# A change to a kernel

A Trainium2 kernel in Tile for eight cores. Each change is traced through the code before it is run; then its result is given, and at the end why.

## The inputs

From the reference program:

~~~python
D_MODEL = 1024
BATCH = 1
SEQ = 1024
DEPTH = 1
PLE_DIM = 256
BRANCH_WIDTH = D_MODEL // 2
N_BRANCH = 3
FOX_HEAD_DIM = 64
FOX_HEADS = BRANCH_WIDTH // FOX_HEAD_DIM
FOX_WIDTH = FOX_HEADS * FOX_HEAD_DIM
FOX_BLOCK = 128
SC_WIDTH = BRANCH_WIDTH
SC_KERNEL = 3
DN_HEAD_DIM = 128
DN_HEADS = BRANCH_WIDTH // DN_HEAD_DIM
DN_WIDTH = DN_HEADS * DN_HEAD_DIM
DN_CONV = 4
DN_CHUNK = 64
D_FF = 128 * ((8 * D_MODEL // 3 + 127) // 128)
FFN_CONV = 3
EPS = 1e-6
IN_SIZES = (3 * FOX_WIDTH, FOX_HEADS, 3 * SC_WIDTH, 3 * DN_WIDTH, DN_HEADS, DN_HEADS, DN_WIDTH, N_BRANCH * D_MODEL)
IN_WIDTH = sum(IN_SIZES)
kernel_name = 'hybrid_fox_shortconv_gdn_parallel_block'
~~~

The reference program's inputs, by name, type and shape, before any split over the cores:

~~~text
x: bfloat16 [1, 1024, 1024]
p: bfloat16 [1, 1, 1024, 256]
g_mix: bfloat16 [1, 1024]
w_in: bfloat16 [1, 1024, 8208]
b_fox_f: bfloat16 [1, 8]
fox_q_gain: bfloat16 [1, 64]
fox_k_gain: bfloat16 [1, 64]
sc_conv_w: bfloat16 [1, 3, 512]
dn_conv_w: bfloat16 [1, 4, 1536]
dn_a_log: bfloat16 [1, 4]
dn_dt_bias: bfloat16 [1, 4]
dn_norm_gain: bfloat16 [1, 128]
w_branch: bfloat16 [1, 3, 512, 1024]
w_o: bfloat16 [1, 1024, 1024]
g_ffn: bfloat16 [1, 1024]
w_up: bfloat16 [1, 1024, 5632]
ffn_conv_w: bfloat16 [1, 3, 5632]
w_down: bfloat16 [1, 2816, 1024]
g_ple: bfloat16 [1, 1024]
w_ple_gate: bfloat16 [1, 1024, 1024]
w_ple: bfloat16 [1, 256, 1024]
~~~

## The kernel

This version passes the check below. Parts that the changes do not touch are left out, as marked.

~~~python
import numpy as np
import ml_dtypes
from concourse import bass, mybir
from concourse.libnrt import PhysicalAddress, get_dma_mask_from_physical, logical_to_physical_core_id
F32 = mybir.dt.float32
F16 = mybir.dt.float16
BF = mybir.dt.bfloat16
ACT = mybir.ActivationFunctionType
OP = mybir.AluOpType
AX = mybir.AxisListType
GROUPS = [list(range(8))]
EPS = 1e-6
def input_shard_spec():
    return {"p": (None, None, ("core_a", "core_b", "hbm"), None)}
def _consts():
# ... lines 16 to 19 left out
    parts = dict(
        ident=(r == c) * 1.0,
# ... lines 22 to 24 left out
        ones=np.ones((128, 128)),
# ... lines 26 to 38 left out
def kernel(tc, ins, outs):
    nc = tc.nc
    V, S, G, T = nc.vector, nc.scalar, nc.gpsimd, nc.tensor
    x, w_in = ins["x"], ins["w_in"]
    pid = nc.partition_id()
    hd = pid // 2
    odd = pid % 2
    cnp, co = _consts()
    cten = nc.inline_tensor(cnp)
    mk = np.ones((8, 2), np.float32)
    mk[0] = 0.0
    mten = nc.inline_tensor(mk)
    from contextlib import ExitStack
    with ExitStack() as root:
        def pool(name, bufs=1, st=root, **kw):
            return st.enter_context(tc.tile_pool(name=name, bufs=bufs, **kw))
        cp = pool("consts")
        wb = pool("wB")
        ex = pool("exch")
        cst = cp.tile([128, cnp.shape[1]], BF, name="cst")
# ... lines 59 to 62 left out
        mhalf = cp.tile([128, 16], F32, name="mhalf")
        nc.vector.memset(mhalf[:], -0.5)
        def prsqrt(dst, src):
            G.tensor_tensor(out=dst, in0=src, in1=mhalf[:, 0:src.shape[-1]], op=OP.pow)
        def rsqrt(dst, src, eps, scale=1.0):
            i_ = min(range(4), key=lambda q: abs(epsn[q] - eps))
            S.activation(out=dst, in_=src, func=ACT.Ln, bias=epsv[0:src.shape[0], i_:i_ + 1], scale=scale)
            return S.activation(out=dst, in_=dst, func=ACT.Exp, scale=-0.5)
# ... lines 71 to 77 stand in the diff
        sm = pool("smalls")
        identf = sm.tile([128, 128], F32, name="identf")
        ident16 = sm.tile([128, 128], F16, name="ident16")
        trif = sm.tile([128, 128], F32, name="trif")
        onesf = sm.tile([128, 128], F32, name="onesf")
        gv = sm.tile([128, 24], F32, name="gv")
        fcw = sm.tile([128, 132], F32, name="fcw")
        msk = sm.tile([128, 2], F32, name="msk")
        x0T = sm.tile([128, 8, 130], BF, name="x0T")
        ple = sm.tile([128, 1024], F32, name="ple")
        gf32 = sm.tile([128, 8], F32, name="gf32")
        gp8 = sm.tile([128, 8], F32, name="gp8")
        stA = ExitStack()
        with stA:
            ap_ = pool("A", st=stA)
            Wc = ap_.tile([128, 8, 704], BF, name="Wc")
            Wn = ap_.tile([128, 8, 67], BF, name="Wn")
            Wg = ap_.tile([128, 8, 384], BF, name="Wg")
            hT = [ap_.tile([128, 8, 512], F16, name=f"hT{h}") for h in range(2)]
            PSUM = bass.MemoryType.PSUM
            psm = stA.enter_context(tc.tile_pool(name="psm", bufs=4, space=PSUM))
            psw = stA.enter_context(tc.tile_pool(name="psw", bufs=2, space=PSUM))
            psf = stA.enter_context(tc.tile_pool(name="psf", bufs=2, space=PSUM))
            def PM(shape=(128, 512), dt=F32, name="pm"):
                return psm.tile(list(shape), dt, name=name, tag="pm")
            def PF(shape=(128, 512), dt=F32, name="pf"):
                return psf.tile(list(shape), dt, name=name, tag="pf")
            def PW(shape=(128, 512), dt=F32, name="pw"):
                return psw.tile(list(shape), dt, name=name, tag="pw")
            iv = pool("iv", bufs=2, st=stA, reuse_waits="tile")
            we = pool("we", bufs=2, st=stA, reuse_waits="tile")
            smp = pool("smp", st=stA)
            dn = pool("dn", st=stA, reuse_waits="tile")
# ... lines 111 to 117 stand in the diff
            for i, n in enumerate(("g_mix", "g_ffn", "g_ple")):
                S.dma_start(out=rows[8 * i:8 * i + 8, :], in_=ins[n][0, :].rearrange("(k p) -> k p", p=128))
            dcw = smp.tile([128, 3, 4], BF, name="dcw")
            dw = ins["dn_conv_w"]
            G.dma_start(out=dcw[:, 1, :], in_=dw[0, :, bass.ds(512 + hd * 128, 128)].rearrange("k c -> c k"))
            G.dma_start(out=dcw[:, 0, :], in_=dw[0, :, bass.ds(hd * 128, 128)].rearrange("k c -> c k"))
            G.dma_start(out=dcw[64:128, 2, :], in_=dw[0, :, bass.ds(1024 + pid * 64, 64)].rearrange("k c -> c k"))
            bsc = smp.tile([128, 4], BF, name="bsc")
            G.dma_start(out=bsc[:, 0:1], in_=ins["b_fox_f"][0:1, bass.ds(pid, 1)].partition_broadcast(128))
            G.dma_start(out=bsc[:, 1:2], in_=ins["dn_dt_bias"][0:1, bass.ds(hd, 1)].partition_broadcast(128))
            G.dma_start(out=bsc[:, 2:3], in_=ins["dn_a_log"][0:1, bass.ds(hd, 1)].partition_broadcast(128))
# ... lines 129 to 132 left out
            def xload(t):
                xt = dn.tile([128, 1024], BF, name=f"xt{t}", tag=xtags[t])
# ... lines 135 to 141 left out
            wcol(Wn[:, :, 0:64], 1024 + pid * 64, 64)
            wcol(Wn[:, :, 64:65], 1536 + pid, 1)
# ... lines 144 to 146 left out
            wcol(Wc[:, :, 448:512], 4104 + pid * 64, 64)
            wcol(Wc[:, :, 384:448], 2056 + pid * 64, 64)
            wcol(Wc[:, :, 0:64], pid * 64, 64)
            wcol(Wc[:, :, 64:128], 512 + pid * 64, 64)
            wcol(Wc[:, :, 512:576], 2568 + pid * 64, 64)
            wcol(Wc[:, :, 576:640], 4624 + pid * 64, 64)
            scw = smp.tile([64, 3], BF, name="scw")
            nc.sync.dma_start(out=scw[:], in_=ins["sc_conv_w"][0, :, bass.ds(pid * 64, 64)].rearrange("k c -> c k"))
            qkg = smp.tile([128, 1], BF, name="qkg")
            nc.sync.dma_start(out=qkg[0:64, :], in_=ins["fox_q_gain"][0, :].rearrange("(c o) -> c o", o=1))
            nc.sync.dma_start(out=qkg[64:128, :], in_=ins["fox_k_gain"][0, :].rearrange("(c o) -> c o", o=1))
            dng = smp.tile([64, 1], BF, name="dng")
            nc.sync.dma_start(out=dng[:], in_=ins["dn_norm_gain"][0, bass.ds(odd * 64, 64)].rearrange("(c o) -> c o", o=1))
            wcol(Wc[:, :, 640:704], 1544 + pid * 64, 64)
            for n in range(3):
                wcol(Wg[:, :, n * 128:(n + 1) * 128], 5136 + n * 1024 + pid * 128, 128)
            D = nc.sync
            D.dma_start(out=msk[:], in_=mten[bass.ds(pid, 1), :].partition_broadcast(128))
            fcr = smp.tile([66, 2, 128], BF, name="fcr")
# ... lines 166 to 169 left out
            pown = smp.tile([128, 256], BF, name="pown")
            D.dma_start(out=pown[:], in_=ins["p"][0, 0, :, :])
            xown = smp.tile([128, 1024], BF, name="xown")
            D.dma_start(out=xown[:], in_=x[0, bass.ds(pid * 128, 128), :])
            xhal = smp.tile([2, 1024], BF, name="xhal")
            D.dma_start(out=xhal[:], in_=x[0, bass.ds(((pid + 7) % 8) * 128 + 126, 2), :])
            D.dma_start(out=Wple[:], in_=ins["w_ple"][0].rearrange("(k p) d -> p k d", p=128))
            for n in range(3):
                D.dma_start(out=Wbr[n][:], in_=ins["w_branch"][0, n, :, :].rearrange("(q b) d -> q b d", b=4))
# ... lines 179 to 181 left out
            man = ExitStack()
            man.enter_context(tc.manual_schedule(engines={ET.PE, ET.Activation, ET.DVE, ET.Pool}))
            HS = [slice(0, 512), slice(512, 1024)]
            def proj(W, c0, M, h, P):
                ps = P()
                for k in range(8):
                    T.matmul(out=ps[0:M, :], lhsT=W[:, k, c0:c0 + M], rhs=hT[h][:, k, :], start=k == 0, stop=k == 7)
                return ps
            def bch(a, n=128):
                return a.unsqueeze(2).to_broadcast([128, a.shape[1], n])
# ... lines 192 to 198 stand in the diff
            sgm = we.tile([64, 3, 64], F16, name="sgm", bufs=1)
            vaug = dn.tile([128, 8, 65], F16, name="vaug")
            lg = dn.tile([128, 3, 8], F32, name="lg")
            qa = dn.tile([98, 1024], F16, name="qa")
# ... lines 203 to 209 stand in the diff
            gmix32 = sm.tile([128, 8], F32, name="gmix32")
            sqt, sst, rrt, xht, ptt = [], [], [], [], []
            sst = [dn.tile([128, 1], F32, name=f"ss{t}") for t in range(8)]
            rrt = [dn.tile([128, 1], F32, name=f"rr{t}") for t in range(8)]
            for t in range(8):
                sq = dn.tile([128, 1024], BF, name=f"sq{t}", tag=("EG", "Em")[t % 2])
                S.activation(out=sq[:], in_=xts[t][:], func=ACT.Square, accum_out=sst[t][:])
            for t in range(8):
                G.tensor_scalar(out=sst[t][:], in0=sst[t][:], scalar1=1024 * EPS, scalar2=None, op0=OP.add)
                prsqrt(rrt[t][:], sst[t][:])
            def xscale(t):
                xh = dn.tile([128, 1024], F16, name=f"xh{t}", tag=("gz", "vnbx", "qn")[t % 3])
                xht.append(xh)
                if t in (5, 7):
                    S.activation(out=xh[:], in_=xts[t][:], func=ACT.Copy, scale=rrt[t][:])
                else:
                    V.tensor_scalar(out=xh[:], in0=xts[t][:], scalar1=rrt[t][:], scalar2=None, op0=OP.mult)
            def xtp(t):
                pt = PM((128, 8, 128), F16)
                for k in range(8):
                    T.transpose(out=pt[:, k, :], in_=xht[t][:, k * 128:(k + 1) * 128], identity=ident16[:])
                ptt.append(pt)
            def xev(t):
                V.tensor_tensor(out=hT[t // 4][:, :, t % 4 * 128:(t % 4 + 1) * 128], in0=ptt[t][:], in1=gmix32[:].unsqueeze(2).to_broadcast([128, 8, 128]), op=OP.mult)
            xscale(0)
            V.tensor_copy(out=gv[:], in_=pt[:])
# ... lines 236 to 244 left out
            for c in (1, 0, 2):
                for k in range(4):
                    if c < 2:
                        G.tensor_scalar(out=dgm[:, c * 4 + k, :], in0=ident16[:], scalar1=dcw[:, c, k:k + 1], scalar2=None, op0=OP.mult)
                    else:
                        G.tensor_scalar(out=dgm[64:128, c * 4 + k, 0:64], in0=ident16[64:128, 64:128], scalar1=dcw[64:128, c, k:k + 1], scalar2=None, op0=OP.mult)
                if c == 1:
                    G.memset(vaug[:], 1.0)
                    G.tensor_copy(out=trif[:], in_=C("tri"))
# ... lines 254 to 259 stand in the diff
            G.memset(ka[96:98, :], 256.0)
            def newpad():
                pad = we.tile([128, 1028], F16, name="pad", tag="h2", bufs=3)
                V.memset(pad[:, 0:3], 0.0)
                return pad
            def dnconv(pad, c, lo, hi, h, P):
                n = hi - lo
                pc = P()
# ... lines 268 to 270 left out
            def l2half(src, dst, h, P, eps):
                sqb = we.tile([128, 512], BF, name="sqb", tag="sqh", bufs=2)
# ... lines 273 to 275 left out
                for t in range(4):
                    T.matmul(out=ps[:, t:t + 1], lhsT=sqb[:, t * 128:(t + 1) * 128], rhs=C("ones", 1), start=True, stop=True)
                sr = dn.tile([128, 4], F32, name="sr", tag="sr", bufs=2)
                V.tensor_scalar(out=sr[:], in0=ps[:], scalar1=eps, scalar2=None, op0=OP.add)
                r16 = dn.tile([128, 4], F16, name="r16", tag="r16", bufs=2)
                prsqrt(r16[:], sr[:])
                yield
                pr = P()
                for t in range(4):
                    T.matmul(out=pr[:, t * 128:(t + 1) * 128], lhsT=r16[:, t:t + 1].to_broadcast([128, 128]), rhs=ident16[:], start=True, stop=True)
# ... lines 286 to 293 left out
            scp = we.tile([64, 1026], F16, name="scp", bufs=1)
            scs = we.tile([64, 1024], F16, name="scs", tag="f4", bufs=3)
            cvs = we.tile([64, 1024], F16, name="cvs", tag="f4", bufs=3)
            def tanhmul(dst, ps, lo, hi):
                th = we.tile([128, 512], F16, name="th", tag="th")
                S.activation(out=th[lo:hi, :], in_=ps[lo:hi, :], func=ACT.Tanh, scale=0.5)
                return lambda: V.scalar_tensor_tensor(out=dst, in0=th[lo:hi, :], scalar=1.0, in1=ps[lo:hi, :], op0=OP.add, op1=OP.mult)
# ... lines 301 to 308 left out
            def fillw():
                padq = newpad()
                for h in range(2):
                    pq = yield from pstep(Wc, 128, 128, h, PW)
                    yield
                    S.activation(out=padq[:, 3 + h * 512:515 + h * 512], in_=pq[:], func=ACT.Copy)
# ... lines 315 to 318 left out
                S.activation(out=padv[64:128, 3:515], in_=p3[64:128, :], func=ACT.Copy)
# ... lines 320 to 329 left out
                S.activation(out=padv[64:128, 515:1027], in_=p3[64:128, :], func=ACT.Copy)
# ... lines 331 to 353 left out
                for h in range(2):
# ... lines 355 to 358 left out
                    S.activation(out=cvs[:, HS[h]], in_=pcv[0:64, :], func=ACT.Copy)
# ... lines 360 to 364 left out
                for n in range(3):
                    for h in range(2):
                        ps = yield from pstep(Wg, n * 128, 128, h, PW)
                        yield
                        S.activation(out=gvw[:, h * 4:h * 4 + 4, n, 2:130], in_=as4(ps[:]), func=ACT.Tanh, scale=0.5)
            def fillf():
# ... lines 371 to 375 left out
                    d = foxn(h, p0)
                    for _ in d:
                        yield
                pt = PF((128, 8, 128), F16)
                for t in range(8):
                    T.transpose(out=pt[64:66, t, :], in_=ncp[:, t, :], identity=ident16[:])
                yield
# ... lines 383 to 400 stand in the diff
                S.activation(out=sqf[:], in_=p0[:], func=ACT.Square)
                p0s = we.tile([128, 512], F32, name="p0s", tag="f4", bufs=3)
                V.tensor_copy(out=p0s[:], in_=p0[:])
                yield
                prs_ = PF((128, 8), name="prs")
                for t in range(4):
                    T.matmul(out=prs_[:, 2 * t:2 * t + 2], lhsT=sqf[:, t * 128:(t + 1) * 128], rhs=C("blk64")[:, 63:65], start=True, stop=True)
                fsr = dn.tile([128, 8], F32, name="fsr", tag="fsr", bufs=2)
                V.tensor_scalar(out=fsr[:], in0=prs_[:], scalar1=64 * EPS, scalar2=None, op0=OP.add)
                fr = dn.tile([128, 8], F16, name="fr", tag="fr", bufs=2)
                prsqrt(fr[:], fsr[:])
                yield
                yield
                frb = we.tile([128, 4, 2, 64], F16, name="frb", tag="frb", bufs=1)
                V.tensor_copy(out=frb[:], in_=fr[:].rearrange("p (t s) -> p t s", s=2).unsqueeze(3).to_broadcast([128, 4, 2, 64]))
# ... lines 416 to 425 left out
            def foxpass():
                for i in range(8):
                    n = (i + 1) * 128
                    for h in range(0, n, 512):
# ... lines 430 to 433 left out
                        if last:
                            T.matmul(out=ps[:, i * 128 - h:n - h], lhsT=C("ident"), rhs=C("biasS"), start=False, stop=True)
                        yield
                        V.reduce_max(out=nm[:, h // 512, i:i + 1], in_=ps[:, 0:e - h], axis=AX.X)
                    if i % 4 == 3:
# ... lines 439 to 445 left out
                        pt = PF((128, 4, 128), F16)
                        for j in range(4):
                            T.transpose(out=pt[96:98, j, :], in_=mp[:, i - 3 + j, :], identity=ident16[:])
                        V.tensor_copy(out=qa[96:98, (i - 3) * 128:(i + 1) * 128], in_=pt[96:98].rearrange("p a b -> p (a b)"))
                        yield
                for h in range(2):
# ... lines 452 to 454 left out
                    def pv(kj, o, pe):
                        for q in range(o // 128, 4):
                            T.matmul(out=py[:, q, :], lhsT=pe[:, q * 128 - o:q * 128 - o + 128], rhs=vaug[:, kj, :], start=kj + q == 0, stop=kj == h * 4 + q, skip_group_check=True)
                    for kj in range(nk):
# ... lines 459 to 464 left out
                        if dg:
                            T.matmul(out=ps[:, 0:128], lhsT=C("ident"), rhs=C("biasT"), start=False, stop=True)
                        pe = wk.tile([128, 512], F16, name="pe", tag="pe", bufs=3)
# ... lines 468 to 474 left out
                    ry = dn.tile([128, 4], F32, name="ry", tag="ry", bufs=2)
                    V.reciprocal(out=ry[:], in_=py[:, :, 64])
                    yn = wk.tile([128, 4, 64], F16, name="yn", tag="yn", bufs=1)
                    V.tensor_tensor(out=yn[:], in0=py[:, :, 0:64], in1=bch(ry[:], 64), op=OP.mult)
                    yield
                    pt = PF((64, 4, 128), F16)
                    for q in range(4):
                        T.transpose(out=pt[:, q, :], in_=yn[:, q, :], identity=ident16[:])
                    S.activation(out=tx(0, h), in_=pt[:], func=ACT.Copy)
                    yield
            thr = [fillf(), fillw()]
            def pump(n=1):
                for _ in range(n):
                    for t_ in thr:
                        next(t_, None)
            padk = newpad()
            S.activation(out=padk[:, 3:515], in_=pk0[:], func=ACT.Copy)
# ... lines 492 to 500 left out
            pk1 = proj(Wc, 256, 128, 1, PM)
            w2 = dn.tile([128, 2, 8], F32, name="w2")
            V.tensor_scalar(out=w2[:, 0, :], in0=lg[:, 0, :], scalar1=bsc[:, 0:1], scalar2=-1.0, op0=OP.add, op1=OP.mult)
            V.tensor_scalar(out=w2[:, 1, :], in0=lg[:, 2, :], scalar1=bsc[:, 1:2], scalar2=None, op0=OP.add)
# ... lines 505 to 508 left out
            S.activation(out=e2[:], in_=e2[:], func=ACT.Exp, scale=-1.0)
            S.activation(out=e2[:], in_=e2[:], func=ACT.Ln, bias=1.0)
            S.activation(out=padk[:, 515:1027], in_=pk1[:], func=ACT.Copy)
# ... lines 512 to 515 left out
            V.scalar_tensor_tensor(out=sp[:], in0=w2[:], scalar=0.0, in1=e2[:], op0=OP.max, op1=OP.add)
# ... lines 517 to 523 left out
            V.tensor_tensor_scan(out=lfp[:, 1:8], data0=sp[:, 0, 0:7], data1=sp[:, 0, 0:7], initial=0.0, op0=OP.add, op1=OP.bypass)
            V.tensor_scalar(out=bet[:], in0=bet[:], scalar1=1.0, scalar2=None, op0=OP.add)
            V.reciprocal(out=bet[:], in_=bet[:])
            pck = [dnconv(padk, 1, 0, 128, 0, PM)]
            fk0 = tanhmul(kT[:, HS[0]], pck[0], 0, 128)
            pgs = []
            for h in range(2):
                pg = PM()
                for j in range(4):
                    for q in range(2):
                        T.matmul(out=pg[:, j * 128:(j + 1) * 128], lhsT=ggs[:, q, h * 4 + j:h * 4 + j + 1].to_broadcast([128, 128]), rhs=C("tri"), start=j + q == 0, stop=q == 1, skip_group_check=True)
# ... lines 535 to 540 left out
            pck.append(dnconv(padk, 1, 0, 128, 1, PM))
# ... lines 542 to 548 left out
            for h in range(2):
                for j in range(4):
                    T.matmul(out=pgs[h][:, j * 128:(j + 1) * 128], lhsT=C("ident"), rhs=C("biasT"), start=False, stop=True, skip_group_check=True)
            lk = [l2half(kT, kn, h, PM, 4 * EPS) for h in range(2)]
# ... lines 553 to 576 left out
            G.tensor_copy(out=identf[:], in_=C("ident"))
            for k in range(3):
                G.tensor_scalar(out=sgm[:, k, :], in0=ident16[0:64, 0:64], scalar1=scw[:, k:k + 1], scalar2=None, op0=OP.mult)
            G.memset(scp[:, 0:2], 0.0)
            G.memset(Ss[:, 0, :], 0.0)
# ... lines 582 to 584 left out
            P1T = we.tile([128, 8, 128], F16, name="P1T", bufs=1)
# ... lines 586 to 588 left out
            for g in range(2):
                gs = slice(g * 4, g * 4 + 4)
                pG = PM()
# ... lines 592 to 597 left out
                V.tensor_tensor(out=P1T[:, gs], in0=NT[:, gs], in1=mcast("ident", 4), op=OP.add)
                pump()
            IG = dn.tile([128, 8, 128], F16, name="IG")
            def masks(nm_, tl):
                for g in range(2):
                    gs = slice(g * 4, g * 4 + 4)
                    G.tensor_tensor(out=tl[:, gs], in0=AT[:, gs], in1=mcast(nm_, 4), op=OP.mult)
            XT = dn.tile([128, 8, 128], F16, name="XT", tag="O32")
            def mmg(lhs, rhs, add=None, name="t", dst=None):
                ps = PM((128, 4, 128))
                for j in range(4):
                    T.matmul(out=ps[:, j, :], lhsT=lhs[:, j, :], rhs=rhs[:, j, :], start=True, stop=True)
                d = iv.tile([128, 4, 128], F16, name=name, tag="iv", bufs=16)[:] if dst is None else dst
                if add is not None:
                    defer.append(lambda: V.tensor_tensor(out=d, in0=ps[:], in1=add, op=OP.add))
                else:
                    defer.append(lambda: S.activation(out=d, in_=ps[:], func=ACT.Copy))
# ... lines 615 to 620 left out
            def tpg(src, name):
                ps = PM((128, 4, 128), F16)
                for j in range(4):
                    T.transpose(out=ps[:, j, :], in_=src[:, j, :], identity=ident16[:])
                d = iv.tile([128, 4, 128], F16, name=name, tag="iv", bufs=16)
                defer.append(lambda: S.activation(out=d[:], in_=ps[:], func=ACT.Copy))
# ... lines 627 to 633 left out
            def each(f, extra=0):
                for g in range(2):
                    f(st[g], g)
                    pump()
                    for _ in range(extra):
                        next(thr[1], None)
# ... lines 640 to 643 left out
            masks("o32", O32)
            each(lambda d, g: d.update(P=mmg(d["N4"], d["P"], d["P"], name="P3T"), N8=mmg(d["N4T"], d["N4"], name="N8")), 1)
            each(lambda d, g: d.update(XT=mmg(d["N8"], d["P"], d["P"], name="P4T")), 1)
            masks("o64", O64)
            each(lambda d, g: d.update(X=tpg(d["XT"], "X16")), 1)
            masks("o128", O128)
            lq = [l2half(qT, qn, h, PM, 4 * EPS) for h in range(2)]
            for lv in ("O32", "O64"):
# ... lines 652 to 661 left out
                if lv == "O32":
                    next(lq[0]); next(lq[1])
                    G.tensor_tensor(out=IG[:], in0=mcast("ident"), in1=bch(egs[:, 2, :]), op=OP.mult)
# ... lines 665 to 667 left out
            def nat(g):
                gs = slice(g * 4, g * 4 + 4)
                pt = PM((128, 4, 192), F16)
                for j in range(4):
                    ch = g * 4 + j
                    T.transpose(out=pt[:, j, 64:192], in_=kn[:, ch * 128:(ch + 1) * 128], identity=ident16[:])
                    T.transpose(out=pt[:, j, 0:64], in_=vT[:, ch * 128:(ch + 1) * 128], identity=ident16[0:64, 0:64])
                V.tensor_tensor(out=RV[:, gs, 64:192], in0=pt[:, :, 64:192], in1=bch(egs[:, 0, gs]), op=OP.mult)
                V.tensor_tensor(out=kd[:, gs], in0=pt[:, :, 64:192], in1=bch(egs[:, 1, gs]), op=OP.mult)
                S.activation(out=RV[:, gs, 0:64], in_=pt[:, :, 0:64], func=ACT.Copy, scale=0.5)
            for g in range(2):
                d = st[g]
                mmg(d["Y"], d["XT"], d["XT"], dst=XT[:, g * 4:(g + 1) * 4, :])
                nat(g)
                pump()
                flush()
            for _ in thr[1]:
                pass
            V.tensor_copy(out=gvw[:, 1:8, :, 0:2], in_=gvw[:, 0:7, :, 128:130])
# ... lines 687 to 693 stand in the diff
                for j in range(2):
                    T.matmul(out=ps[:, j, :], lhsT=XT[:, g * 2 + j, :], rhs=RV[:, g * 2 + j, :], start=True, stop=True)
                V.tensor_tensor(out=UK[:, g * 2:g * 2 + 2, :], in0=ps[:], in1=bch(bet[:, g * 2:g * 2 + 2], 192), op=OP.mult)
                if g % 2:
                    pump()
            MT = dn.tile([128, 8, 128], F16, name="MT", tag="MTx")
            def mtg(g):
                gs = slice(g * 4, g * 4 + 4)
                pM = PM((128, 4, 128))
# ... lines 703 to 705 left out
            def chain(ch):
                ps = PM((128, 64))
# ... lines 708 to 726 left out
            def qkg_(g):
                pQ = PM()
# ... lines 729 to 740 left out
            def outg(g):
                gs = slice(g * 4, g * 4 + 4)
                pT_ = PM((128, 4, 64))
# ... lines 744 to 748 left out
                pvn = PM((128, 4, 64))
# ... lines 750 to 754 left out
                po = PM()
                for j in range(4):
                    ch = g * 4 + j
                    c = slice(ch * 128, (ch + 1) * 128)
                    T.matmul(out=po[0:64, j * 128:(j + 1) * 128], lhsT=Ss[:, ch, :], rhs=qd[:, c], start=True, stop=False)
                    T.matmul(out=po[0:64, j * 128:(j + 1) * 128], lhsT=vnb[:, ch, :], rhs=QK[:, ch, :], start=False, stop=True)
                S.activation(out=tx(2, g), in_=as4(po[0:64, :]), func=ACT.Copy)
                V.tensor_tensor(out=tx(3, g), in0=as4(po[0:64, :]), in1=as4(gz[:, HS[g]]), op=OP.mult)
                yield
            og = [outg(0), outg(1)]
            for _ in range(3):
# ... lines 766 to 774 stand in the diff
            V.tensor_copy(out=pT[:], in_=pt[:])
            pt = PM((128, 2, 66), BF)
            for v in range(2):
                T.transpose(out=pt[:, v, :], in_=fcr[:, v, :], identity=C("ident")[0:66, 0:66])
            V.tensor_copy(out=fcw[:].rearrange("p (v k) -> p v k", v=2), in_=pt[:])
            for h in range(2):
                pl = PM(name="ple")
                for k in range(2):
                    T.matmul(out=pl[:], lhsT=pT[:, k, :], rhs=Wple[:, k, h * 512:(h + 1) * 512], start=k == 0, stop=k == 1)
                V.tensor_scalar(out=ple[:, HS[h]], in0=pl[:], scalar1=0.5, scalar2=None, op0=OP.mult)
# ... lines 785 to 793 stand in the diff
            Wup, Wdn = {}, {}
# ... lines 795 to 801 stand in the diff
                Wup[i] = u
            def ldn(i):
                n = 4 if i < 5 else 2
# ... lines 805 to 811 stand in the diff
            for i in range(NPRE):
                lup(i, False)
            for i in range(3):
                ldn(i)
                for j in (NPRE + 2 * i, NPRE + 2 * i + 1):
                    if j < 11:
                        lup(j, True)
            for i in range(3, 6):
                ldn(i)
            Wpg = []
            for n in range(2):
                u = wb.tile([128, 4, 1024], BF, name=f"Wpg{n}", tag=f"s{3 + n}")
                nc.sync.dma_start(out=u[:], in_=ins["w_ple_gate"][0, n * 512:(n + 1) * 512].rearrange("(k p) d -> p k d", p=128))
                Wpg.append(u)
            bp = pool("B", st=stB, reuse_waits="tile")
            bw = pool("Bw", bufs=2, st=stB, reuse_waits="tile")
            psA = stB.enter_context(tc.tile_pool(name="psB1", bufs=4, space=bass.MemoryType.PSUM, reuse_waits="tile"))
            psX = stB.enter_context(tc.tile_pool(name="psB2", bufs=1, space=bass.MemoryType.PSUM, reuse_waits="tile"))
            def Q1(shape=(128, 390), dt=F32):
# ... lines 831 to 877 stand in the diff
                ps = Q1((128, 130))
                for k in range(8):
                    T.matmul(out=ps[:], lhsT=Wo[k // 4][:, k % 4, d * 128:(d + 1) * 128], rhs=mg[:, k, :], start=k == 0, stop=k == 7)
                V.scalar_tensor_tensor(out=x1[:, d, :], in0=ps[:], scalar=0.5, in1=x0T[:, d, :], op0=OP.mult, op1=OP.add)
                S.activation(out=xs[:, d, :], in_=x1[:, d, :], func=ACT.Square)
# ... lines 883 to 893 stand in the diff
            S.activation(out=r1[:], in_=rl[:], func=ACT.Exp, scale=-0.5)
            S.preload_act_table_set("silu_and_others")
            h2 = x1g
            for c in range(4):
                V.tensor_tensor(out=h2[:, c * 2:c * 2 + 2, :], in0=x1g[:, c * 2:c * 2 + 2, :], in1=r1[:].unsqueeze(1).to_broadcast([128, 2, 130]), op=OP.mult)
            fv_ = fcw[:].rearrange("p (v k t) -> p v k t", v=2, k=3)
# ... lines 900 to 906 stand in the diff
                for v in range(2):
                    for k in range(8):
                        o = i % 2 * 128
                        T.matmul(out=ps[:, v, :], lhsT=Wup[i // 2][:, v, k, o:o + 128], rhs=h2[:, k, :], start=k == 0, stop=k == 7)
                cv = [bw.tile([128, 128], F32, name=f"cv{v}", tag=f"c{v}") for v in range(2)]
                for v in range(2):
                    S.activation(out=cv[v][:], in_=ps[:, v, 0:128], func=ACT.Identity, scale=fv_[:, v, 0, i:i + 1])
                for v in range(2):
                    for k in (1, 2):
                        V.scalar_tensor_tensor(out=cv[v][:], in0=ps[:, v, k:k + 128], scalar=fv_[:, v, k, i:i + 1], in1=cv[v][:], op0=OP.mult, op1=OP.add)
                sg = bw.tile([128, 128], F32, name="sg", tag="b2", bufs=3)
                S.activation(out=sg[:], in_=cv[0][:], func=ACT.Silu)
                at = att[i] = bw.tile([128, 128], F16, name="at", bufs=4)
                (V if i == 21 else G).tensor_tensor(out=at[:], in0=sg[:], in1=cv[1][:], op=OP.mult)
                if i >= LAG:
# ... lines 922 to 965 stand in the diff
            fin(2)
            fin(3)
            man.close()
            oq = outs[0][0]
            every = [wd.tile([128, 7, 256], BF, name=f"every{q}", tag=f"u{q}") for q in range(4)]
            with tc.collective(replica_groups=GROUPS, shared_outs=[e[:] for e in every], sems=4) as cc:
                for arm in tc.SwitchCoreId([ET.Pool, ET.SP]):
                    rank = arm.logical % 8
                    phys = [logical_to_physical_core_id(arm.logical - rank + r, arm.node_id_4, trn_type="TRN2") for r in range(8)]
                    masks = [get_dma_mask_from_physical(phys[r], phys[0]) for r in range(8)]
                    if rank == 0:
                        cc.wait_entry_barrier(synchronizes=[e[:] for e in every])
                        for q in range(4):
                            cc.wait_inc(cc.sems[q], sum(bin(m).count("1") for m in masks[1:]), acquire=[every[q][:]])
                        for e in (0, 4, 1, 5, 2, 6, 7, 3):
                            q = e % 4
                            cs = slice(q * 256, (q + 1) * 256)
# ... lines 983 to 990 stand in the diff
~~~

## The check

Each version is built for the chip and then run in the instruction-level simulator with its race detector on. The run must end, and the outputs must be finite and agree with the reference within bounds. A version can fail by a data race, a semaphore race, a deadlock, NaN or inf, wrong values, a read of memory that it has not written, or a refusal by the build. The simulator fills memory that was never written with NaN and refuses most reads of bytes that still belong to an earlier tile. Tile gives a tile its slot at its first write; tiles of one tag take their slots in the order in which the code first writes them, while other ready work may be reordered; a deadlock over slots is found when the kernel is built.

## Change 1, to the kernel above

~~~diff
--- before.py
+++ after.py
@@ -71,7 +71,8 @@
         def C(k, n=128):
             return cst[:, co[k]:co[k] + n]
         gates_rx = ex.tile([128, 8, 390], F16, name="gates_rx")
-        y_rx = ex.tile([128, 4, 520], F16, name="y_rx")
+        yf_rx = ex.tile([128, 4, 130], F16, name="yf_rx")
+        ya_rx = ex.tile([128, 4, 390], F16, name="ya_rx")
         Wbr = [wb.tile([128, 4, 1024], BF, name=f"Wbr{n}", tag=f"s{n}") for n in range(3)]
         Wo = [wb.tile([128, 4, 1024], BF, name=f"Wo{n}", tag=f"s{3 + n}") for n in range(2)]
         Wple = wb.tile([128, 2, 1024], BF, name="Wple")
@@ -111,7 +112,8 @@
             wk = pool("wk", bufs=2, st=stA, reuse_waits="tile")
             late = pool("late", st=stA, reuse_waits="tile")
             gates_tx = late.tile([128, 8, 390], F16, name="gates_tx")
-            y_tx = late.tile([64, 8, 520], F16, name="y_tx")
+            yf_tx = late.tile([64, 8, 130], F16, name="yf_tx")
+            ya_tx = late.tile([64, 8, 390], F16, name="ya_tx")
             S.preload_act_table_set("natural_log_exp_and_others")
             S.dma_start(out=cst[:], in_=cten[:, :])
             rows = smp.tile([24, 128], BF, name="rows")
@@ -192,7 +194,9 @@
             def mcast(k, g=8):
                 return C(k).unsqueeze(1).to_broadcast([128, g, 128])
             def tx(sec, h):
-                return y_tx[:, h * 4:h * 4 + 4, sec * 130 + 2:sec * 130 + 130]
+                if sec == 0:
+                    return yf_tx[:, h * 4:h * 4 + 4, 2:130]
+                return ya_tx[:, h * 4:h * 4 + 4, sec * 130 - 128:sec * 130]
             def as4(a):
                 return a.rearrange("p (s t) -> p s t", s=4)
             dgm = we.tile([128, 12, 128], F16, name="dgm", bufs=1)
@@ -203,7 +207,7 @@
             ka = dn.tile([98, 1024], F16, name="ka")
             Ss = dn.tile([128, 8, 64], F16, name="Ss")
             gvw = gates_tx[:].rearrange("p s (c t) -> p s c t", c=3)
-            yv = y_tx[:].rearrange("p s (c t) -> p s c t", c=4)
+            yv = ya_tx[:].rearrange("p s (c t) -> p s c t", c=3)
             V.tensor_copy(out=ident16[:], in_=C("ident"))
             pt = PF((128, 24), BF)
             T.transpose(out=pt[:], in_=rows[:], identity=C("ident")[0:24, 0:24])
@@ -254,6 +258,7 @@
                     G.tensor_copy(out=onesf[:], in_=C("ones"))
             G.memset(gvw[:, 0, :, 0:2], 0.0)
             G.memset(yv[:, 0, :, 0:2], 0.0)
+            G.memset(yf_tx[:, 0, 0:2], 0.0)
             G.memset(qa[64:98, :], 0.0)
             G.memset(ka[64:98, :], 0.0)
             G.memset(qa[64:66, :], 1.0)
@@ -383,18 +388,6 @@
                 V.tensor_copy(out=ka[64:66, :], in_=pt[64:66].rearrange("p a b -> p (a b)"))
                 yield from foxpass()
             pT = smp.tile([128, 2, 128], BF, name="pT")
-            def fillo():
-                pt = PM((128, 8, 128), BF)
-                for k in range(8):
-                    T.transpose(out=pt[:, k, :], in_=xown[:, k * 128:(k + 1) * 128], identity=C("ident"))
-                yield
-                V.tensor_copy(out=x0T[:, :, 2:130], in_=pt[:])
-                pt = PM((128, 8, 2), BF)
-                for k in range(8):
-                    T.transpose(out=pt[:, k, :], in_=xhal[:, k * 128:(k + 1) * 128], identity=C("ident")[0:2, 0:2])
-                yield
-                V.tensor_scalar(out=x0T[:, :, 0:2], in0=pt[:], scalar1=msk[:, 0:1], scalar2=None, op0=OP.mult)
-                yield
             qg = dn.tile([128, 1], F32, name="qg")
             def foxn(h, p0):
                 sqf = we.tile([128, 512], BF, name="sqf", tag="sqh", bufs=2)
@@ -687,7 +680,6 @@
             with tc.collective(replica_groups=GROUPS, shared_outs=[gates_rx[:]], sems=1) as cc:
                 inc = cc.remote_dma_broadcast_einops(gates_rx[:], gates_tx[:], remote_sem=cc.sems[0], rearrange="R p S f -> S p R f")
                 cc.wait_inc(cc.sems[0], inc, acquire=[gates_rx[:]])
-            thr[1] = fillo()
             UK = dn.tile([128, 8, 192], F16, name="UK")
             for g in range(4):
                 ps = PM((128, 2, 192))
@@ -766,9 +758,25 @@
                 for o_ in og:
                     next(o_)
                     pump()
+            V.tensor_copy(out=yv[:, 1:8, :, 0:2], in_=yv[:, 0:7, :, 128:130])
+            ycc = ExitStack()
+            cc = ycc.enter_context(tc.collective(replica_groups=GROUPS, shared_outs=[ya_rx[:], yf_rx[:]], sems=2))
+            inca = cc.remote_dma_broadcast_einops(ya_rx[:], ya_tx[:], remote_sem=cc.sems[0], rearrange="R (a b) S f -> S (R a) b f", sizes={"b": 4})
             pump(1000)
             S.preload_act_table_set("natural_log_exp_and_others")
-            V.tensor_copy(out=yv[:, 1:8, :, 0:2], in_=yv[:, 0:7, :, 128:130])
+            V.tensor_copy(out=yf_tx[:, 1:8, 0:2], in_=yf_tx[:, 0:7, 128:130])
+            incf = cc.remote_dma_broadcast_einops(yf_rx[:], yf_tx[:], remote_sem=cc.sems[1], rearrange="R (a b) S f -> S (R a) b f", sizes={"b": 4})
+            cc.wait_inc(cc.sems[0], inca, acquire=[ya_rx[:]])
+            cc.wait_inc(cc.sems[1], incf, acquire=[yf_rx[:]])
+            ycc.close()
+            pt = PM((128, 8, 128), BF)
+            for k in range(8):
+                T.transpose(out=pt[:, k, :], in_=xown[:, k * 128:(k + 1) * 128], identity=C("ident"))
+            V.tensor_copy(out=x0T[:, :, 2:130], in_=pt[:])
+            pt = PM((128, 8, 2), BF)
+            for k in range(8):
+                T.transpose(out=pt[:, k, :], in_=xhal[:, k * 128:(k + 1) * 128], identity=C("ident")[0:2, 0:2])
+            V.tensor_scalar(out=x0T[:, :, 0:2], in0=pt[:], scalar1=msk[:, 0:1], scalar2=None, op0=OP.mult)
             pt = PM((128, 2, 128), BF)
             for k in range(2):
                 T.transpose(out=pt[:, k, :], in_=pown[:, k * 128:(k + 1) * 128], identity=C("ident"))
@@ -785,9 +793,6 @@
             V.tensor_scalar(out=gf32[:], in0=gv[:, 8:16], scalar1=1.0 / 16, scalar2=None, op0=OP.mult)
             V.tensor_scalar(out=gp8[:], in0=gv[:, 16:24], scalar1=1.0 / 256, scalar2=None, op0=OP.mult)
             man.close()
-            with tc.collective(replica_groups=GROUPS, shared_outs=[y_rx[:]], sems=1) as cc:
-                inc = cc.remote_dma_broadcast_einops(y_rx[:], y_tx[:], remote_sem=cc.sems[0], rearrange="R (a b) S f -> S (R a) b f", sizes={"b": 4})
-                cc.wait_inc(cc.sems[0], inc, acquire=[y_rx[:]])
         stB = ExitStack()
         with stB:
             wd = pool("wD", st=stB, reuse_waits="tile")
@@ -795,7 +800,7 @@
             def lup(i, gated):
                 u = wd.tile([128, 2, 8, 256], BF, name=f"Wup{i}", tag=f"u{i}")
                 if gated:
-                    G.tensor_copy(out=u[0:1, 0, 0, 0:1], in_=y_rx[0:1, 0, 0:1])
+                    G.tensor_copy(out=u[0:1, 0, 0, 0:1], in_=yf_rx[0:1, 0, 0:1])
                 for v in range(2):
                     o = v * 2816 + i * 256
                     nc.sync.dma_start(out=u[:, v], in_=ins["w_up"][0, :, o:o + 256].rearrange("(k p) d -> p k d", p=128))
@@ -805,7 +810,7 @@
                 pl_, tg = (wd, f"d{i}") if i < 3 else (wb, f"s{i - 3}")
                 u = pl_.tile([128, 4, 1024], BF, name=f"Wdn{i}", tag=tg)
                 if i < 3:
-                    G.tensor_copy(out=u[0:1, 0, 0:1], in_=y_rx[0:1, 0, 0:1])
+                    G.tensor_copy(out=u[0:1, 0, 0:1], in_=yf_rx[0:1, 0, 0:1])
                 nc.sync.dma_start(out=u[:, 0:n, :], in_=ins["w_down"][0, i * 512:i * 512 + n * 128, :].rearrange("(k p) d -> p k d", p=128))
                 Wdn[i] = u
             NPRE = 6
@@ -831,47 +836,45 @@
                 return psA.tile(list(shape), dt, name="q1", tag="q1")
             man = ExitStack()
             man.enter_context(tc.manual_schedule(engines={ET.PE, ET.Activation, ET.DVE, ET.Pool}))
-            yr = y_rx[:].rearrange("p b (c t) -> p b c t", c=4)
+            yr = ya_rx[:].rearrange("p b (c t) -> p b c t", c=3)
             osq = bp.tile([128, 4, 130], BF, name="osq")
-            S.activation(out=osq[:], in_=yr[:, :, 2, :], func=ACT.Square)
+            S.activation(out=osq[:], in_=yr[:, :, 1, :], func=ACT.Square)
             ydn = bp.tile([128, 4, 130], F16, name="ydn")
-            gat, pn2 = {}, {}
-            def br01(d):
-                ps = Q1((128, 2, 130))
-                for n in range(2):
+            psb, gmt, gat = {}, {}, {}
+            def br(d, ns):
+                if d not in psb:
+                    psb[d] = Q1((128, 3, 130))
+                for n in ns:
                     for b in range(4):
-                        T.matmul(out=ps[:, n, :], lhsT=Wbr[n][:, b, d * 128:(d + 1) * 128], rhs=yr[:, b, n, :], start=b == 0, stop=b == 3)
-                gm = bw.tile([128, 2, 130], F32, name="gm", tag="b1", bufs=3)
-                V.scalar_tensor_tensor(out=gm[:].rearrange("p a b -> p (a b)"), in0=gates_rx[:, d, 0:260], scalar=1.0, in1=ps[:].rearrange("p a b -> p (a b)"), op0=OP.add, op1=OP.mult)
-                gat[d] = gas[:, d, :]
-                G.tensor_tensor(out=gas[:, d, :], in0=gm[:, 0, :], in1=gm[:, 1, :], op=OP.add)
-            def br2(d):
-                ps = Q1((128, 130))
-                for b in range(4):
-                    T.matmul(out=ps[:], lhsT=Wbr[2][:, b, d * 128:(d + 1) * 128], rhs=ydn[:, b, :], start=b == 0, stop=b == 3)
-                g2 = bw.tile([128, 130], F32, name="g2", tag="b2", bufs=3)
-                V.scalar_tensor_tensor(out=g2[:], in0=gates_rx[:, d, 260:390], scalar=1.0, in1=ps[:], op0=OP.add, op1=OP.mult)
-                V.tensor_tensor(out=mg[:, d, :], in0=gas[:, d, :], in1=g2[:], op=OP.add)
+                        rhs = (yf_rx[:, b, :], yr[:, b, 0, :], ydn[:, b, :])[n]
+                        T.matmul(out=psb[d][:, n, :], lhsT=Wbr[n][:, b, d * 128:(d + 1) * 128], rhs=rhs, start=b == 0, stop=b == 3)
             mg = bp.tile([128, 8, 130], F16, name="mg", tag="mg")
-            gas = bp.tile([128, 8, 130], F32, name="gas", tag="x2")
-            br01(0)
-            pso = psX.tile([128, 130], F32, name="pso", tag="pxn")
+            def mgf(d):
+                V.tensor_tensor(out=mg[:, d, :], in0=gat[d][:], in1=gmt[d][:, 2, :], op=OP.add)
+            br(0, (1,))
+            pso = psX.tile([128, 130], F32, name="pso", tag="pxna")
             for b in range(4):
                 T.matmul(out=pso[:], lhsT=C("blk32"), rhs=osq[:, b, :], start=b == 0, stop=b == 3)
             orr = bp.tile([128, 130], F32, name="orr")
             rsqrt(orr[:], pso[:], 128.0 * EPS, 1.0 / 128)
-            br01(1)
-            V.tensor_tensor(out=ydn[:], in0=yr[:, :, 3, :], in1=orr[:].unsqueeze(1).to_broadcast([128, 4, 130]), op=OP.mult)
-            for d in range(2, 8):
-                br01(d)
-                if d > 2:
-                    br2(d - 3)
-            for d in range(5, 8):
-                br2(d)
+            V.tensor_tensor(out=ydn[:], in0=yr[:, :, 2, :], in1=orr[:].unsqueeze(1).to_broadcast([128, 4, 130]), op=OP.mult)
+            for d in range(1, 4):
+                br(d, (1,))
+            for d in range(4):
+                br(d, (0,))
+            for d in range(8):
+                br(d, (2,) if d < 4 else (0, 1, 2))
+                gm = gmt[d] = bw.tile([128, 3, 130], F16, name="gm", tag="b1", bufs=3)
+                V.scalar_tensor_tensor(out=gm[:].rearrange("p a b -> p (a b)"), in0=gates_rx[:, d, :], scalar=1.0, in1=psb[d][:].rearrange("p a b -> p (a b)"), op0=OP.add, op1=OP.mult)
+                ga = gat[d] = bw.tile([128, 130], F16, name="ga", tag="b2", bufs=3)
+                (V if d == 7 else G).tensor_tensor(out=ga[:], in0=gm[:, 0, :], in1=gm[:, 1, :], op=OP.add)
+                if d:
+                    mgf(d - 1)
+            mgf(7)
             x1 = bp.tile([128, 8, 130], F32, name="x1")
             x1g = bp.tile([128, 8, 130], F16, name="x1g")
             xs = bp.tile([128, 8, 130], BF, name="x1sq", tag="sqB")
-            psn = psX.tile([128, 130], F32, name="psn", tag="pxn")
+            psn = psX.tile([128, 130], F32, name="psn", tag="pxnb")
             def psq(d):
                 T.matmul(out=psn[:], lhsT=C("ones"), rhs=xs[:, d, :], start=d == 0, stop=d == 7)
             for d in range(8):
@@ -883,11 +886,11 @@
                 V.tensor_scalar(out=x1g[:, d, :], in0=x1[:, d, :], scalar1=gf32[:, d:d + 1], scalar2=None, op0=OP.mult)
                 if d > 1:
                     psq(d - 2)
-            px = psX.tile([128, 8, 128], F32, name="px", tag="px")
-            T.matmul(out=px[:, 0:4, :], lhsT=identf[:], rhs=x1[:, 0:4, 2:130], start=True, stop=False, skip_group_check=True)
+            px = [psX.tile([128, 4, 128], F32, name=f"px{c}", tag=f"px{c}") for c in range(2)]
+            T.matmul(out=px[0][:], lhsT=identf[:], rhs=x1[:, 0:4, 2:130], start=True, stop=False, skip_group_check=True)
             psq(6)
             psq(7)
-            T.matmul(out=px[:, 4:8, :], lhsT=identf[:], rhs=x1[:, 4:8, 2:130], start=True, stop=False, skip_group_check=True)
+            T.matmul(out=px[1][:], lhsT=identf[:], rhs=x1[:, 4:8, 2:130], start=True, stop=False, skip_group_check=True)
             rl = bp.tile([128, 130], F32, name="rl")
             r1 = bp.tile([128, 130], F16, name="r1")
             S.activation(out=rl[:], in_=psn[:], func=ACT.Ln, bias=epsv[:, 1:2], scale=1.0 / (1024 * 256))
@@ -900,7 +903,7 @@
             att = {}
             def down(i):
                 for d in range(8):
-                    T.matmul(out=px[:, d, :], lhsT=Wdn[i // 4][:, i % 4, d * 128:(d + 1) * 128], rhs=att[i][:], start=False, stop=i == 21, skip_group_check=True)
+                    T.matmul(out=px[d // 4][:, d % 4, :], lhsT=Wdn[i // 4][:, i % 4, d * 128:(d + 1) * 128], rhs=att[i][:], start=False, stop=i == 21, skip_group_check=True)
             LAG = 2
             for i in range(22):
                 ps = Q1((128, 2, 130))
@@ -922,44 +925,46 @@
                     down(i - LAG)
             for i in range(22 - LAG, 22):
                 down(i)
-            x2 = bp.tile([128, 8, 128], F32, name="x2", tag="x2")
-            xg = bp.tile([128, 8, 128], F16, name="xg", tag="mg")
-            x2s = bp.tile([128, 8, 128], BF, name="x2s", tag="sqB")
+            x2 = [bp.tile([128, 4, 128], F32, name=f"x2{c}") for c in range(2)]
+            xg = [bp.tile([128, 4, 128], F16, name=f"xg{c}") for c in range(2)]
+            x2s = [bp.tile([128, 4, 128], BF, name=f"x2s{c}") for c in range(2)]
             for d in range(4):
-                V.tensor_scalar(out=xg[:, d, :], in0=px[:, d, :], scalar1=gp8[:, d:d + 1], scalar2=None, op0=OP.mult)
-                S.activation(out=xg[:, 4 + d, :], in_=px[:, 4 + d, :], func=ACT.Copy, scale=gp8[:, 4 + d:5 + d])
-            for c in range(2):
-                V.tensor_copy(out=x2[:, c * 4:c * 4 + 4], in_=px[:, c * 4:c * 4 + 4])
-                S.activation(out=x2s[:, c * 4:c * 4 + 4], in_=x2[:, c * 4:c * 4 + 4], func=ACT.Square)
+                V.tensor_scalar(out=xg[0][:, d, :], in0=px[0][:, d, :], scalar1=gp8[:, d:d + 1], scalar2=None, op0=OP.mult)
+                S.activation(out=xg[1][:, d, :], in_=px[1][:, d, :], func=ACT.Copy, scale=gp8[:, 4 + d:5 + d])
+            V.tensor_copy(out=x2[0][:], in_=px[0][:])
+            S.activation(out=x2[1][:], in_=px[1][:], func=ACT.Copy)
+            V.tensor_tensor(out=x2s[0][:], in0=x2[0][:], in1=x2[0][:], op=OP.mult)
+            S.activation(out=x2s[1][:], in_=x2[1][:], func=ACT.Square)
             r2s = bp.tile([128, 1], F32, name="r2s")
             r2 = bp.tile([128, 1], F32, name="r2")
-            pxn = psX.tile([128, 8, 128], F32, name="pxn", tag="pxn")
-            mine = bp.tile([128, 4, 256], BF, name="mine")
+            pxn = [psX.tile([128, 4, 128], F32, name=f"pxn{c}", tag="pxn" + "ab"[c]) for c in range(2)]
+            mine = [bp.tile([128, 256], BF, name=f"mine{q}") for q in range(4)]
             lgt = {}
             def logits(q):
                 lgt[q] = Q1((128, 256))
-                for k in (0, 4, 1, 5, 2, 6, 3, 7):
-                    T.matmul(out=lgt[q][:], lhsT=xg[:, k, :], rhs=Wpg[k // 4][:, k % 4, q * 256:(q + 1) * 256], start=k == 0, stop=k == 7)
+                ks = (0, 4, 1, 5, 2, 6, 3, 7)
+                for k in ks:
+                    T.matmul(out=lgt[q][:], lhsT=xg[k // 4][:, k % 4, :], rhs=Wpg[k // 4][:, k % 4, q * 256:(q + 1) * 256], start=k == 0, stop=k == 7)
             def xt4(c):
-                for d in range(c * 4, c * 4 + 4):
-                    T.transpose(out=pxn[:, d, :], in_=x2[:, d, :], identity=identf[:])
+                for d in range(4):
+                    T.transpose(out=pxn[c][:, d, :], in_=x2[c][:, d, :], identity=identf[:])
             def fin(q):
                 c = slice(q * 256, (q + 1) * 256)
                 th = bw.tile([128, 256], F32, name="th", tag="b1", bufs=3)
                 S.activation(out=th[:], in_=lgt[q][:], func=ACT.Tanh, scale=r2[:])
                 V.scalar_tensor_tensor(out=th[:], in0=th[:], scalar=1.0, in1=ple[:, c], op0=OP.add, op1=OP.mult)
-                V.tensor_tensor(out=mine[:, q, :], in0=th[:], in1=pxn[:, 2 * q:2 * q + 2, :].rearrange("p a b -> p (a b)"), op=OP.add)
+                V.tensor_tensor(out=mine[q][:], in0=th[:], in1=pxn[q // 2][:, q % 2 * 2:q % 2 * 2 + 2, :].rearrange("p a b -> p (a b)"), op=OP.add)
             K2 = 1.0 / (256.0 * 32.0 * 0.5) ** 2
             logits(0)
             xt4(0)
             prs = Q1((128, 1))
             for d in range(8):
-                T.matmul(out=prs[:], lhsT=x2s[:, d, :], rhs=C("ones", 1), start=d == 0, stop=d == 7)
+                T.matmul(out=prs[:], lhsT=x2s[d // 4][:, d % 4, :], rhs=C("ones", 1), start=d == 0, stop=d == 7)
             V.tensor_scalar(out=r2s[:], in0=prs[:], scalar1=K2, scalar2=1024 * EPS * K2, op0=OP.mult, op1=OP.add)
-            prsqrt(r2[:], r2s[:])
+            V.tensor_tensor(out=r2[:], in0=r2s[:], in1=mhalf[:, 0:1], op=OP.pow)
+            xt4(1)
             logits(1)
             fin(0)
-            xt4(1)
             logits(2)
             fin(1)
             logits(3)
@@ -983,8 +988,8 @@
                             if e < 4:
                                 nc.sync.dma_start(out=oq[128:1024, cs].rearrange("(r p) f -> p r f", p=128), in_=every[q][:])
                             else:
-                                nc.sync.dma_start(out=oq[0:128, cs], in_=mine[:, q, :])
+                                nc.sync.dma_start(out=oq[0:128, cs], in_=mine[q][:])
                     else:
                         to = PhysicalAddress.from_phys(phys[0], node_id=arm.node_id_4)
                         for q in range(4):
-                            cc.remote_dma(every[q][:, rank - 1, :], mine[:, q, :], remote_sem=cc.sems[q], pid=to.pnc, routing_id=to.rid, dma_engine_mask=masks[rank])
+                            cc.remote_dma(every[q][:, rank - 1, :], mine[q][:], remote_sem=cc.sems[q], pid=to.pnc, routing_id=to.rid, dma_engine_mask=masks[rank])
~~~

### Trace

1. Hunks in order.
 - `y_rx` becomes `yf_rx` [128,4,130] and `ya_rx` [128,4,390].
 - `y_tx` splits the same way in `late`; `tx`, `yv` and one memset follow.
 - `fillo` and `thr[1] = fillo()` go; the x0T work becomes straight code after the exchange.
 - The y collective moves inside the manual schedule, with two sends and two semaphores.
 - The gates of `lup` and `ldn` read `yf_rx`.
 - The branch phase uses one 3×130 PSUM tile per `d`. `gas` goes, and `gm`/`ga` become F16.
 - Tags `pxn` and `px` split into `pxna`, `pxnb`, `px0`, `px1`.
 - `x2`, `xg`, `x2s`, `mine` become separate tiles, and the old tags `x2`, `mg`, `sqB` are no longer shared by them.
 - The `r2` power moves to the Vector engine.

2. Index check of the split. Section 1 gives columns `1*130-128` = 2 to 130, section 2 gives 132:260, section 3 gives 262:390. Section 0 uses `yf_tx[..., 2:130]`. Columns 0:2 of slot 0 come from the two memsets, and those of slots 1..7 from the two `tensor_copy` lines. Reading side: `yr[:, :, 1]` is old section 2, `yr[:, :, 2]` old section 3, and `yr[:, b, 0]` section 1. Every column is written and the naming agrees.

3. Can the `ya` send precede its data? Section 1 comes from the short-convolution path; its writes are in left-out lines. `fillw` is drained by `for _ in thr[1]: pass`. Sections 2 and 3 are written in `outg` before its last `yield`, within the three `next(o_)` rounds if the left-out part holds two yields, which the old copy also needed. The halo copy then stands ahead of the send. Section 0 is written in `foxpass`, drained by `pump(1000)`, and only then copied and sent. After the removal of `fillo`, `thr[1]` is an exhausted generator, so `next(t_, None)` returns quietly.

4. Semaphores: `cc.sems[0]` takes only the `ya` increments and `cc.sems[1]` only the `yf` ones. Each `wait_inc` names its own buffer, and both sends precede both waits on every core. No increment can meet the other wait, and no core holds back a send until a peer finishes waiting. The gate copy reads `yf_rx`, acquired by the second wait.

5. Moved x0T block: `xown`, `xhal` and `msk` are written by earlier DMAs. The bf16 [128,8,128] PSUM tile is 2048 bytes, one bank. x0T is first read in the `x1` step, after this block.

6. PSUM in phase B: `q1` has 4 banks (3×130×4 = 1560 bytes each), and `pxna`, `pxnb`, `px0`, `px1` one each: 8, which fits.
 - Slots: `br(0..3)` take all four. Trip 4 asks for a slot after trip 0's `gm` read was issued; trip 7 reuses that of trip 3. No cycle.
 - Accumulation: within one bank, each group has ended before the next starts. The Trainium skill's PSUM page says `first_mm` clears bits, not data, so the finished sum stays. Each bank of `px` gets its own start.

7. Tail slots: `logits(0)`, `prs`, `logits(1)`, `logits(2)` fill `q1`; `logits(3)` reuses that of `prs`, last read by the `r2s` line. `xt4(1)` precedes `fin(2)`. `fin(1)` reads `pxn[0][:, 2:4]`, written by `xt4(0)`. `gm` has 3 slots, and `mgf(d-1)` reads trip d-1 during trip d. The Vector pow has two SBUF inputs, both starting at partition 0.

8. Does phase B still fit in SBUF? The tags that were shared are now separate. Bytes per partition, after the change:
 - `wd`: 11 × 8192 (u0..u10) + 3 × 8192 = 114688.
 - `wb`: 5 × 8192 + 4096 = 45056.
 - `ex`: 6240 + 1040 + 3120 = 10400.
 - `sm`: 512+256+512+512+96+528+8+2080+4096+32+32+32 = 8696.
 - `bp`: osq 1040, ydn 1040, mg 2080, orr 520, x1 4160, x1g 2080, x1sq 2080, rl 520, r1 260, x2 4096, xg 2048, x2s 2048, r2s and r2 8, mine 2048 = 24028.
 - `Bw`: b1 3×1024, b2 3×512, c0 and c1 2×512 each, at 4×256 = 7680.
 Sum 210548, before the `consts` pool.

9. The `consts` pool: `cst` is bf16. The printed lines use ident, tri, ones, blk64, blk32, biasS, biasT, o32, o64 and o128, each at the default width of 128: at least 10 × 256 = 2560 bytes if laid side by side. `mhalf` adds 64 and `epsv` about 16. The total is then at least 213188. The masks in left-out lines can only add.

10. The limit: the Trainium skill's SBUF page gives 224 KiB active less 16 KiB of DMA-descriptor scratch, about 208 KiB, which is 212992. The total exceeds that by about 196 bytes, before padding and any further mask.

11. Resolving that against the passing version: there `bp` had one 4160-byte `x2` tag holding `gas` and `x2`, while `xg` sat in `mg` and `x2s` in `sqB`. That makes 24028 - 4096 - 2048 - 2048 + 4160 = 19996. `Bw` had b1 3×1040 and b2 3×520, so 7752. The old sum is 178840 + 19996 + 7752 = 206588, plus 2640 = 209228, which fits with 3764 to spare. The change adds 3960. Could a lifetime save it? `mg`, `x1sq` and `x1` are dead by the tail, but a tag keeps its slot while its pool is open, and `bp` stays open through `stB`. The old sharing of tags was what reused the bytes of `mg` and `x1sq`.

12. Weighing: the exchange, slots, banks and indices close on the printed lines. The one place that does not close is phase B's space: about 3960 bytes of growth against at most 3764 spare. The exact width of `cst` and the builder's exact reserve are not printed, so the margin is narrow. If the reserve is the stated 16 KiB, the build would be expected to find no room for the last tiles of `B` or `Bw`, before anything runs. The forecast is a build refusal for lack of space, with a pass as the alternative if the reserve is smaller.

Verdict before the run: the build refuses it (chance of passing: 45 in 100).

### Result

The version was refused by the build.

~~~text
ValueError: Not enough space for pool "Bw" with 7.5 kb per partition, max_allocated=0 in MemoryType.SB. There was 6.65625 kb per partition left
Pool allocated at kernel.py:54
~~~

## Trying a fix

Steps 8 to 12 found it: pool `Bw` needs 7.5 kb (their 7680 bytes) and 6.65625 kb is left, so 864 bytes are missing. The untagged `xg`, `x2s`, `x2` tiles set it off. `x2s` can take the dead `osq` and `ydn` slots, staying two tiles.

~~~diff
--- before.py
+++ after.py
@@ -838,7 +838,7 @@
             man.enter_context(tc.manual_schedule(engines={ET.PE, ET.Activation, ET.DVE, ET.Pool}))
             yr = ya_rx[:].rearrange("p b (c t) -> p b c t", c=3)
-            osq = bp.tile([128, 4, 130], BF, name="osq")
+            osq = bp.tile([128, 4, 130], BF, name="osq", tag="sqa")
             S.activation(out=osq[:], in_=yr[:, :, 1, :], func=ACT.Square)
-            ydn = bp.tile([128, 4, 130], F16, name="ydn")
+            ydn = bp.tile([128, 4, 130], F16, name="ydn", tag="sqb2")
             psb, gmt, gat = {}, {}, {}
             def br(d, ns):
@@ -928,5 +928,5 @@
             x2 = [bp.tile([128, 4, 128], F32, name=f"x2{c}") for c in range(2)]
             xg = [bp.tile([128, 4, 128], F16, name=f"xg{c}") for c in range(2)]
-            x2s = [bp.tile([128, 4, 128], BF, name=f"x2s{c}") for c in range(2)]
+            x2s = [bp.tile([128, 4, 128], BF, name=f"x2s{c}", tag=("sqa", "sqb2")[c]) for c in range(2)]
             for d in range(4):
                 V.tensor_scalar(out=xg[0][:, d, :], in0=px[0][:, d, :], scalar1=gp8[:, d:d + 1], scalar2=None, op0=OP.mult)
~~~

Each `x2s` half is 1024 bytes and fits a 1040-byte slot, so 2048 bytes are freed against 864 missing. `osq` is last read by the `pso` matmuls and `ydn` by `br(7, ...)`, both long before `x2s` is written, so no cycle over slots arises. The remaining risk is a fault the refusal hid, in the split exchange or the Vector `pow`; a pass is more likely. Chance of passing: 77 in 100.

The patched version stopped with an error in the simulator.

~~~text
concourse.bass_interp.WorkerFailure: Worker process crashed during simulation: 1 (exit code 1), 2 (exit code 1), 3 (exit code 1), 4 (exit code 1), 5 (exit code 1), 6 (exit code 1), 7 (exit code 1), 8 (exit code 1)
Worker 1 raised NotImplementedError: DVE TensorTensor wait:S[DVE_88]>=313 out=[dt.float32@r2_2839_set:[[1, 128], [1, 1]]] in=[dt.float32@r2s_2838_set:[[1, 128], [1, 1]], dt.float32@mhalf_118_set:[[16, 128], [1, 1]]] op=AluOpType.pow  update:S[DVE_88]++1 layer=timed_kernel: pow has no VectorE implementation on trn2 (neuron-cc rejects it); use GpSimd
(The other workers' errors are in this exception's `raised`, and on stderr.)
~~~

### A second try, on top of the first

The run shows the space fault gone: the build passes, and a fault it had hidden now shows. The message names a DVE TensorTensor with `op=AluOpType.pow`, output `r2`, inputs `r2s` and `mhalf`, and says that pow has no VectorE implementation on trn2. That is the line `V.tensor_tensor(out=r2[:], in0=r2s[:], in1=mhalf[:, 0:1], op=OP.pow)`, which change 1 put in place of `prsqrt(r2[:], r2s[:])`. `prsqrt` issues the same power with the same operands on `G`, as every other printed power does, and no other printed line gives a pow to `V`. A repair can put this power on GpSimd, so that one line goes back to `prsqrt`. Both operands lie in SBUF, which GpSimd can reach; the rest of the change stays.

~~~diff
--- before.py
+++ after.py
@@ -962,5 +962,5 @@
                 T.matmul(out=prs[:], lhsT=x2s[d // 4][:, d % 4, :], rhs=C("ones", 1), start=d == 0, stop=d == 7)
             V.tensor_scalar(out=r2s[:], in0=prs[:], scalar1=K2, scalar2=1024 * EPS * K2, op0=OP.mult, op1=OP.add)
-            V.tensor_tensor(out=r2[:], in0=r2s[:], in1=mhalf[:, 0:1], op=OP.pow)
+            prsqrt(r2[:], r2s[:])
             xt4(1)
             logits(1)
~~~

The power runs on GpSimd as in the passing version, on [128,1] SBUF operands. `r2s` is written by the Vector engine before it and `fin(0)` reads `r2` after it, so Tile orders both and no cycle forms. Workers reached this late instruction, so most of the split exchange has executed. What remains is the short tail, the final gather, the output comparison and any race reported at the end. Chance of passing: 87 in 100.

The patched version passed the check.

The run confirms both mends together in the simulator; the patched version was not run on a chip. The patch cures both faults. It gives up the Vector power, and the `x2s` halves now share slots with `osq` and `ydn`; the dead tag `sqB` could hold one half instead. The first try named `x2` among the tiles that set the fault off, but `gas` is gone and `x2` takes 64 bytes less than the old slot; only `xg` and `x2s` add bytes. "Workers reached this late instruction" is shown for Worker 1 only, as the other workers' errors are not printed. The split sends and the other hunks were not tested alone.

## Why change 1 failed

Tile's rule decides the space: without `offset=`, tiles of one tag share slots, different tags do not, a tile without a tag goes by its name, and a slot stays taken while its pool is open. Before the change `x2` shared its slot with `gas`, `xg` sat in `mg` and `x2s` in `sqB`. Afterwards `xg` and `x2s` add 4096 bytes, while the `x2` slot shrinks by 64 and `Bw` by 72, which leaves the growth of 3960.

The second fault has its own rule, given by the simulator's message: VectorE on trn2 implements no pow. The helper `prsqrt`, which issues the power on `G`, protected that line before the change.

On a chip. The build refuses this version, so no program exists and nothing reaches a chip.

The trace in hindsight. The forecast of a build refusal was right. Steps 8 to 11 decided it: they listed the separate tiles, added up phase B and compared it with the passing version. Recounted, 210548, 206588, 3960 and 196 all hold.

The 196 bytes were a lower bound; the shortage was 864. With the limit of about 208 KiB of step 10, about 206,000 bytes were taken before `Bw`, against the 205508 listed, so roughly 500 lie in padding or left-out lines, which steps 9 and 10 allowed for. The message does not print the limit or the reserve.

Step 7 checked only where the inputs of the `r2` power start, not whether the engine has the operation, and so missed the second fault; step 12's "The one place that does not close" is too narrow by that line. Step 3 rested on left-out lines for the yields in `outg`, and step 9 on a guess at the widths of `cst` and `epsv`. The patched version keeps the split exchange, the banks and the indices of steps 2 to 6 and passes, which agrees with those steps without testing each of them alone.

To carry over. When tiles that shared tags get tags or names of their own, add the pool up again in bytes, each tag times its bufs, and compare the growth with the spare of the passing version, since without `offset=` the slot of a dead tile serves only its own tag while the pool is open. When an operation moves to another engine, check first that this engine implements it.
